# A change to a kernel

A Trainium2 kernel in raw Bass. Each change is traced through the code before it is run; then its result is given, and at the end why.

## The inputs

From the reference program:

~~~python
D_MODEL = 1024
BATCH = 1
SEQ = 512
DEPTH = 2
DEC_BATCH = 1
DEC_SEQ = 32
PAST_LEN = 512
CHUNK = 64
Q_BLOCK = 128
N_EVEN = (DEPTH + 1) // 2
N_ODD = DEPTH // 2
A_WIDTH = D_MODEL // 2
A_QK_DIM = 64
A_V_DIM = 2 * A_QK_DIM
A_HEADS = A_WIDTH // A_V_DIM
B_WIDTH = D_MODEL // 2
B_DK = 128
B_HEADS = B_WIDTH // B_DK
B_DV = B_WIDTH // B_HEADS
C_WIDTH = D_MODEL
C_DK = 128
C_DV = 128
C_HEADS = C_WIDTH // C_DK
CONV_W = 4
D_FF = 2816
EVEN_PROJ = 3 * A_WIDTH + 4 * B_WIDTH
ODD_PROJ = 4 * C_WIDTH + 2 * C_HEADS
NORM_EPS = 1e-6
DIFF_NORM_EPS = 1e-5
kernel_name = 'hybrid_streaming_encoder_step'
~~~

## The kernel

This version passes the check below. Parts that the changes do not touch are left out, as marked.

~~~python
import math
from contextlib import ExitStack
import numpy as np
import concourse.bass as bass
from concourse import mybir
F32 = mybir.dt.float32
F32R = mybir.dt.float32r
I32 = mybir.dt.int32
ACT = mybir.ActivationFunctionType
ALU = mybir.AluOpType
AX_X = mybir.AxisListType.X
ds = bass.ds
P = 128
D = 1024
KT = D // P
SEQ = 512
DEC = 32
T = SEQ + DEC
# ... lines 19 to 26 left out
HEADS = 4
BLK = 128
NB = SEQ // BLK
LEVELS = 7
DEC_LEVELS = 5
CONV = 4
PADT = (CONV - 1) + SEQ + (CONV - 1) + DEC
NEG = -1.0e30
# ... lines 35 to 37 left out
class Sig:
    def __init__(self, ctx, nc, name, credit=0):
        self.sem = ctx.enter_context(nc.semaphore(name))
        self.credit = credit
    def at(self, count):
        value = count + self.credit
        return max(value, 0) if isinstance(value, int) else value
    def credit_by(self, eng):
        eng.sem_inc(self.sem, self.credit)
# ... lines 47 to 54 left out
def constants():
# ... lines 56 to 64 left out
    causal = np.where(t >= s, 0.0, NEG).astype(np.float32)
# ... lines 66 to 81 left out
class Overlay:
    def __init__(self, nc, start, end):
        self.nc, self.at, self.end = nc, start, end
    def buf(self, name, shape, dt=F32):
        size = 4 * int(np.prod(shape[1:]))
        where = self.at
        self.at += (size + 31) // 32 * 32
        assert self.at <= self.end, f"{name}: {self.at - self.end} bytes too many"
        return self.nc.alloc_sbuf_tensor_at(name, shape, dt, offset=where)
def program(nc, io, stop_after=None):
    with ExitStack() as ctx:
        build(nc, ctx, io)
def build(nc, ctx, io):
    def sb(name, shape, dt=F32):
        return ctx.enter_context(nc.sbuf_tensor(name, shape, dt))
    passed = {eng.engine: ctx.enter_context(nc.semaphore(f"passed_{name}"))
              for name, eng in (("act", nc.scalar), ("pool", nc.gpsimd), ("dve", nc.vector), ("pe", nc.tensor))}
    def set_apart(eng):
        eng.sem_inc(passed[eng.engine], 1)
    def sig(name, credit=0):
        return Sig(ctx, nc, name, credit)
# ... lines 103 to 109 left out
    ident = sb("ident", [P, P])
# ... lines 111 to 116 left out
    ps = ctx.enter_context(nc.psum_tensor("ps", [P, 8, 512], F32))
# ... lines 118 to 132 left out
    arena = Overlay(nc, base.at, top)
# ... lines 134 to 147 left out
    mixer = Overlay(nc, arena.at, top)
# ... lines 149 to 185 left out
    dv = Overlay(nc, mixer.at, top)
    db = dv.buf("db", [P, 24, T])
    dtail = dv.buf("dtail", [P, 24, 6])
    wab = dv.buf("wab", [P, KT, 16])
    wabh = dv.buf("wabh", [P, KT, 16], F32R)
    wabl = dv.buf("wabl", [P, KT, 16], F32R)
# ... lines 192 to 194 left out
    gcol = dv.buf("gcol", [P, NB + 1, 8])
    gamc = dv.buf("gamc", [P, NB + 1, 8])
    ngamc = dv.buf("ngamc", [P, NB + 1, 8])
    betac = dv.buf("betac", [P, NB + 1, 8])
    nexpa = dv.buf("nexpa", [P, 8])
    dv_in = Overlay(nc, dv.at, top)
# ... lines 201 to 236 stand in the diff
    raw_loaded = [sig(f"raw_loaded{s}") for s in range(2)]
    hi_done = sig("hi_done", 2)
    lo_done = sig("lo_done", 2)
    unit_done = sig("unit_done", 2)
# ... lines 241 to 259 left out
    gate_scaled = sig("gate_scaled", 2)
    gate_silu = sig("gate_silu")
    gate_rstd = sig("gate_rstd")
    h_made = sig("h_made", 2)
# ... lines 264 to 267 left out
    proj_out = sig("proj_out", 4)
# ... lines 269 to 279 left out
    kv_t = sig("kv_t", 1)
    kn_ready = sig("kn_ready")
    vn_ready = sig("vn_ready")
    kv_stored = sig("kv_stored", 16)
    sc_psum = sig("sc_psum", 1)
    biased = sig("biased", 2)
# ... lines 286 to 290 left out
    pt_psum = sig("pt_psum", 2)
    pt_copied = sig("pt_copied", 2)
    o_psum = sig("o_psum", 2)
    o_copied = sig("o_copied", 2)
# ... lines 295 to 298 left out
    hg_q = sig("hg_q", 1)
# ... lines 300 to 302 left out
    hg_s = sig("hg_s", 2)
# ... lines 304 to 306 left out
    hg_oc = sig("hg_oc", 1)
    hg_up = sig("hg_up", 1)
    hg_state = sig("hg_state", 1)
    hg_stored = sig("hg_stored")
    ab_loaded = sig("ab_loaded")
# ... lines 312 to 317 left out
    gam_sum = sig("gam_sum")
    pre_ready = sig("pre_ready")
    tap0 = sig("tap0", 2)
    tap = sig("tap")
    conv_done = sig("conv_done", 2)
# ... lines 323 to 327 left out
    dl_tables = sig("dl_tables")
    dl_state_in = sig("dl_state_in")
# ... lines 330 to 356 stand in the diff
    tail_stored = sig("tail_stored")
    y_scaled = sig("y_scaled")
# ... lines 359 to 366 left out
    def split_hi(act, u, slot, kt=KT):
        act.wait_ge(raw_loaded[slot].sem, raw_loaded[slot].at(8 * (u - slot) + 16))
        set_apart(act)
        act.wait_ge(unit_done.sem, unit_done.at(u - 1))
        set_apart(act)
        nc.scalar.activation(wh[slot][:, 0:kt, :], raw[slot][:, 0:kt, :], ACT.Copy).then_inc(hi_done.sem, 1)
    def split_lo(dve, u, slot, kt=KT):
        dve.wait_ge(hi_done.sem, hi_done.at(u + 1))
        nc.vector.tensor_tensor(wl[slot][:, 0:kt, :], raw[slot][:, 0:kt, :], wh[slot][:, 0:kt, :].bitcast(F32),
                                ALU.subtract).then_inc(lo_done.sem, 1)
# ... lines 377 to 565 left out
    def stream_plain(sp, u0, w, n_pairs, col=lambda j: 2 * UW * j):
# ... lines 567 to 599 left out
    def head_norm_act(act, g, src, work, src_ready, col, dst0, eps_i):
# ... lines 601 to 603 left out
        nc.scalar.activation(work.rearrange("p h (a b) -> p (h a) b", a=2), ps[:, :, 0:TH], ACT.Sqrt,
                             scale=1.0 / P, bias=eps[:, eps_i:eps_i + 1]).then_inc(gn_rms.sem, 1)
# ... lines 606 to 617 left out
    def head_norm_dve(dve, g, src, work, col, dst0, gate=None):
# ... lines 619 to 644 left out
    def att_act(act):
# ... lines 646 to 656 left out
        with act.Fori(0, HEADS) as h:
# ... lines 658 to 681 left out
            def exps(b):
# ... lines 683 to 688 left out
                for m in range(2):
                    ins = nc.scalar.activation(sc[b % 2][:, m, 0:width(b)], sc[b % 2][:, m, 0:width(b)], ACT.Exp,
                                               bias=smax[b % 2][:, 2 + m:3 + m], accum_out=smax[b % 2][:, 4 + m:5 + m])
# ... lines 692 to 719 left out
    def att_dve(dve):
        proj_dve(dve, U_EVEN, 0, 1, 3, lambda i: tile(att, i))
        dve.wait_ge(at_tables.sem, at_tables.at(48))
        with dve.Fori(0, HEADS) as h:
# ... lines 724 to 748 left out
            def combine(b):
                dve.wait_ge(p_exp.sem, p_exp.at(5 * h + b + 1))
                p, w, c0 = b % 2, width(b), 14 * h + 3 * b
# ... lines 752 to 862 left out
    class HBlock:
        def __init__(self, i):
            self.dec = i is None
            self.blocks = (0,) if self.dec else (0, 1)
            self.n = DEC if self.dec else BLK
            self.levels = DEC_LEVELS if self.dec else LEVELS
            self.ev0 = 2 * H_EV if self.dec else H_EV * i
            self.lv0 = 4 * LEVELS if self.dec else 2 * LEVELS * i
            self.blk0 = NB if self.dec else 2 * i
            self.state = hstate[1] if self.dec else hstate[0]
        def ev(self, lev, a):
            return self.ev0 + len(self.blocks) * lev + a + 1
        def lv(self, l, a):
            return self.lv0 + len(self.blocks) * l + a + 1
        def tokens(self, buf, c0, a):
            if self.dec:
                return buf[:, c0:c0 + HEADS, SEQ:T]
            return buf[:, c0:c0 + HEADS, ds((self.blk0 + a) * BLK, BLK)]
# ... lines 881 to 920 left out
    def hgrn_block_dve(dve, hg):
# ... lines 922 to 929 left out
        for l in range(hg.levels):
            half = 1 << l
            for a in hg.blocks:
# ... lines 933 to 943 left out
                mask = hmask[0:n, l * HEADS * 64:(l + 1) * HEADS * 64].rearrange("p (h t) -> p h t", h=HEADS)[:, :, 0:n // 2]
# ... lines 945 to 1033 left out
    def hgrn_dve(dve):
# ... lines 1035 to 1042 left out
        for h in range(HEADS):
            nc.vector.tensor_scalar(hb[:, 4 + h, :], hb[:, 4 + h, :], hlb[:, 8 + h:9 + h], hlb[:, 4 + h:5 + h],
                                    ALU.mult, ALU.add).then_inc(hg_prep.sem, 1)
        for h in range(HEADS):
            dve.wait_ge(hg_prep.sem, hg_prep.at(3 + h))
            nc.vector.tensor_scalar(kbuf[:, h, :], hb[:, 4 + h, :], -1.0, 1.0, ALU.mult, ALU.add).then_inc(hg_prep.sem, 1)
# ... lines 1049 to 1057 left out
    def hgrn_pe(pe):
        pe.wait_ge(gn_rms.sem, gn_rms.at(1))
        proj_pe(pe, U_EVEN + 6, 12, 1, 4)
        pe.wait_ge(proj_out.sem, proj_out.at(28))
# ... lines 1062 to 1065 left out
        head_norm_pe(pe, 1, hb[:, 4:8, :], lambda e: (e.wait_ge(hg_oc.sem, hg_oc.at(NB + 1)), e.wait_ge(hg_state.sem, hg_state.at(10))))
    I_ODD = 28
    GB = NB + 1
    TOK0 = [b * P for b in range(NB)] + [T - P]
    def gates_pe(pe, n):
# ... lines 1071 to 1073 left out
        for b in range(GB):
            t0 = TOK0[b]
            for k in range(KT):
                for a, (r, w) in enumerate(((xh, wabh), (xl, wabh), (xh, wabl))):
                    ins = nc.tensor.matmul(ps[:, 0, 16 * b:16 * b + 16], r[:, k, t0:t0 + P], w[:, k, :],
                                           start=k == 0 and a == 0, stop=k == KT - 1 and a == 2)
            ins = nc.tensor.transpose(ps[:, 1, b:b + 1], rstd[0:1, t0:t0 + P], ident[0:1, 0:1])
            if b == GB - 1:
# ... lines 1082 to 1088 stand in the diff
        act.wait_ge(gt.sem, gt.at(3))
        nc.scalar.activation(gz[:, :, :, 2], gz[:, :, :, 1], ACT.Exp)
        nc.scalar.activation(nexpa[:], adt[:, 0:8], ACT.Exp).then_inc(gta.sem, 1)
        act.wait_ge(gt.sem, gt.at(4))
        nc.scalar.activation(gz[:, :, :, 4], gz[:, :, :, 3], ACT.Ln).then_inc(gta.sem, 1)
        nc.scalar.activation(betac[:], gate_n[:, :, 8:16], ACT.Sigmoid).then_inc(gta.sem, 1)
    def gates_dve(dve):
        dve.wait_ge(ab_hi.sem, ab_hi.at(1))
        nc.vector.tensor_tensor(wabl[:], wab[:], wabh[:].bitcast(F32), ALU.subtract).then_inc(ab_lo.sem, 1)
        dve.wait_ge(ab_psum.sem, ab_psum.at(1))
        nc.vector.memset(gate_n[:], 0.0)
        nc.vector.memset(gcol[:], 0.0)
        nc.vector.tensor_copy(lcol[:, 0:GB], ps[:, 1, 0:GB]).then_inc(gt.sem, 1)
        dve.wait_ge(gt.sem, gt.at(1))
        for b in range(GB):
            src, dst = (slice(0, P), slice(0, P)) if b < NB else (slice(P - DEC, P), slice(0, DEC))
            ins = nc.vector.tensor_scalar(gate_n[dst, b, :], ps[src, 0, 16 * b:16 * b + 16], lcol[src, b:b + 1], None, ALU.mult)
        ins.then_inc(gt.sem, 1)
        dve.wait_ge(gt.sem, gt.at(2))
        nc.vector.tensor_tensor(gz[:, :, :, 0], gate_n[:, :, 0:8], adt[:, 8:16].unsqueeze(1).broadcast_to([P, GB, 8]), ALU.add).then_inc(rs_psum.sem, 1)
# ... lines 1109 to 1111 left out
        nc.vector.tensor_scalar(gz[:, :, :, 3], gz[:, :, :, 2], 1.0, None, ALU.add).then_inc(gt.sem, 1)
        dve.wait_ge(gta.sem, gta.at(2))
        dve.wait_ge(gt.sem, gt.at(4))
        nc.vector.tensor_scalar(gz[:, :, :, 5], gz[:, :, :, 3], -1.0, 1.0e-8, ALU.add, ALU.max).then_inc(gt.sem, 1)
# ... lines 1116 to 1121 left out
        nc.vector.scalar_tensor_tensor(out=gz[:, :, :, 2], in0=gz[:, :, :, 0], scalar=0.0, in1=gz[:, :, :, 4], op0=ALU.max, op1=ALU.add).then_inc(gt.sem, 1)
        dve.wait_ge(gt.sem, gt.at(9))
        for b, n in [(b, P) for b in range(NB)] + [(NB, DEC)]:
            ins = nc.vector.scalar_tensor_tensor(out=gcol[0:n, b, :], in0=gz[0:n, b, :, 2], scalar=-1.0, in1=nexpa[0:n, :], op0=ALU.mult, op1=ALU.mult)
        ins.then_inc(gt.sem, 1)
        dve.wait_ge(gam_sum.sem, gam_sum.at(1))
        nc.vector.tensor_copy(gamc[:], ps[:, 0, 0:8 * GB].rearrange("p (b h) -> p b h", b=GB)).then_inc(gt.sem, 1)
        dve.wait_ge(gt.sem, gt.at(11))
# ... lines 1130 to 1136 stand in the diff
        nc.vector.memset(pre[1][:, 0:3], 0.0)
        dve.wait_ge(rstd_ready.sem, rstd_ready.at(n + 1))
        u0 = U_ODD
        with dve.Fori(0, 6) as j:
            for s in range(2):
                split_lo(dve, u0 + 2 * j + s + 1, 1 - s)
                for c in range(2):
# ... lines 1144 to 1146 left out
                    else:
                        dve.wait_ge(unit_done.sem, unit_done.at(u0 + 2 * j + s + 1))
                    dve.wait_ge(tap0.sem, tap0.at(i - 1))
                    p = 2 * s + c
                    nc.vector.tensor_tensor(pre[c][:, 3:3 + TH], ps[:, 2 * p, 0:TH], rstd[:, 0:TH], ALU.mult)
                    nc.vector.tensor_tensor(pre[c][:, 3 + TH:3 + SEQ], ps[:, 2 * p + 1, 0:SEQ - TH], rstd[:, TH:SEQ], ALU.mult)
                    nc.vector.tensor_copy(pre[c][:, 3 + SEQ:6 + SEQ], cols[:, ds(7 * KT + 4 + 7 * i, 3)])
                    nc.vector.tensor_tensor(pre[c][:, 6 + SEQ:PADT], ps[:, 2 * p + 1, SEQ - TH:TH], rstd[:, SEQ:T], ALU.mult).then_inc(proj_out.sem, 1)
                    dve.wait_ge(proj_out.sem, proj_out.at(I_ODD + i + 1))
# ... lines 1156 to 1158 left out
                    for r in range(1, CONV):
                        if r == 1:
                            dve.wait_ge(tap0.sem, tap0.at(i + 1))
                        else:
                            dve.wait_ge(tap.sem, tap.at(3 * i + r - 1))
                        nc.vector.scalar_tensor_tensor(out=cacc[c][:], in0=pre[c][:, r:r + PADT - 3], scalar=conv_col(i, r),
                                                       in1=cacc[c][:], op0=ALU.mult, op1=ALU.add).then_inc(tap.sem, 1)
# ... lines 1166 to 1174 left out
    def conv_act(act):
        u0 = U_ODD
        with act.Fori(0, 6) as j:
            for s in range(2):
                split_hi(act, u0 + 2 * j + s + 1, 1 - s)
                for c in range(2):
# ... lines 1181 to 1190 left out
                    nc.scalar.activation(out[:, SEQ:T], cacc[c][:, SEQ + 3:SEQ + 3 + DEC], ACT.Silu).then_inc(conv_done.sem, 1)
        proj_act(act, u0 + 12, 2)
        act.wait_ge(proj_out.sem, proj_out.at(I_ODD + 32))
# ... lines 1194 to 1196 left out
    def l2_act(act):
# ... lines 1198 to 1201 left out
        act.wait_ge(conv_done.sem, conv_done.at(24))
        act.wait_ge(proj_out.sem, proj_out.at(I_ODD + 32))
        square(0)
        for m in range(4):
            act.wait_ge(l2_psum.sem, l2_psum.at(m + 1))
            set_apart(act)
            nc.scalar.activation(l2w[m % 2][:].rearrange("p h (a b) -> p (h a) b", a=2), ps[:, :, 0:TH], ACT.Sqrt,
                                 scale=1.0, bias=eps[:, 0:1]).then_inc(l2_rt.sem, 1)
# ... lines 1210 to 1219 left out
    def l2_dve(dve):
        for m in range(4):
            dve.wait_ge(l2_rt.sem, l2_rt.at(m + 1))
            nc.vector.reciprocal(l2w[m % 2][:], l2w[m % 2][:]).then_inc(l2_step.sem, 1)
            dve.wait_ge(l2_step.sem, l2_step.at(2 * m + 1))
            t = l2_tiles(m).rearrange("p h t -> p (h t)")
# ... lines 1226 to 1426 stand in the diff
        act.wait_ge(tail_psum.sem, tail_psum.at(1))
        nc.scalar.activation(tail_rows[:].rearrange("p (a b) -> p a b", a=6), ps[0:6, 0:6, :], ACT.Copy).then_inc(tail_copied.sem, 1)
# ... lines 1429 to 1431 left out
        act.wait_ge(dl_stored.sem, dl_stored.at(64))
        act.wait_ge(tail_stored.sem, tail_stored.at(32))
    def odd_dve(dve, n):
# ... lines 1435 to 1459 stand in the diff
        proj_pe(pe, U_ODD, I_ODD, n, 8)
# ... lines 1461 to 1472 stand in the diff
        pe.wait_ge(gn_rms.sem, gn_rms.at(4))
        for i in range(24):
            ins = nc.tensor.transpose(ps[0:6, i // 4, (i % 4) * P:(i % 4 + 1) * P], dtail[:, i, :], ident[:])
        ins.then_inc(tail_psum.sem, 1)
        pe.wait_ge(tail_copied.sem, tail_copied.at(1))
    def load_pe(pe):
        pe.wait_ge(vec_loaded.sem, vec_loaded.at(16 * VECS))
        pe.wait_ge(consts_set.sem, consts_set.at(1))
        for m in range(KT):
            nc.tensor.transpose(ps[:, 6, 7 * m:7 * m + 7], rows_gain[:, m * P:(m + 1) * P], ident[0:7, 0:7])
        for m in range(24):
            nc.tensor.transpose(ps[:, 6, 7 * (KT + m):7 * (KT + m) + 7], rows_conv[:, m * P:(m + 1) * P], ident[0:7, 0:7])
        for m in range(4):
            nc.tensor.transpose(ps[:, 6, LB + 2 * m:LB + 2 * m + 2], rows_lb[:, m * P:(m + 1) * P], ident[0:2, 0:2])
        nc.tensor.transpose(ps[:, 6, G3:G3 + 3], rows_g3[:], ident[0:3, 0:3]).then_inc(cols_psum.sem, 1)
        nc.tensor.matmul(ps[:, 7, 0:272], ones[0:1, :], row_lam[:], start=True, stop=True).then_inc(lam_psum.sem, 1)
        pe.wait_ge(in_loaded.sem, in_loaded.at(32))
        for m in range(KT):
# ... lines 1491 to 1494 left out
            nc.tensor.transpose(ps[:, 2 * s + 1, 0:DEC], xnat_dec[:, m * P:(m + 1) * P],
                                ident[0:DEC, 0:DEC]).then_inc(xt_done.sem, 1)
        pe.wait_ge(lam_step.sem, lam_step.at(1))
    def load_dve(dve):
# ... lines 1499 to 1501 left out
        for m in range(KT):
# ... lines 1503 to 1505 left out
            nc.vector.tensor_copy(x[:, m, SEQ:T], ps[:, 2 * s + 1, 0:DEC]).then_inc(x_ready.sem, 1)
# ... lines 1507 to 1536 left out
    def output_pe(pe):
        pe.wait_ge(y_scaled.sem, y_scaled.at(KT))
# ... lines 1539 to 1558 left out
    def _(sp):
# ... lines 1560 to 1566 left out
        stream_plain(sp, U_ODD, io["odd_w_in"][0], 8)
        stream_plain(sp, U_ODD + 16, io["odd_w_out"][0], 2)
# ... lines 1569 to 1575 stand in the diff
            for r, name in enumerate(("ffn1_norm", "mix_norm", "ffn2_norm")):
                act.dma_start(rows_gain[3 * l + r:3 * l + r + 1, :], io[name][l:l + 1, :]).then_inc(vec_loaded.sem, 16)
# ... lines 1578 to 1588 left out
        for m in range(KT):
            feed_act(act, 0, m, m % 2)
        act.wait_ge(lam_step.sem, lam_step.at(3))
        nc.scalar.activation(lamv[:, 2:4], lamv[:, 0:2], ACT.Exp).then_inc(lam_exp.sem, 1)
# ... lines 1593 to 1610 left out
        out_act(act, U_FFN[3] + 2 * FJ, OUT_PARTS, 6, True)
# ... lines 1612 to 1618 stand in the diff
        att_pool(pool)
# ... lines 1620 to 1627 left out
        ffn_in_pool(pool, 3, 5)
# ... lines 1629 to 1635 stand in the diff
        nc.vector.memset(ones[:], 1.0).then_inc(consts_set.sem, 1)
# ... lines 1637 to 1655 left out
        out_dve(dve, U_FFN[3] + 2 * FJ, 5, OUT_PARTS, 6, 0.5, True)
# ... lines 1657 to 1663 stand in the diff
        ffn_in_pe(pe, 0, 0)
# ... lines 1665 to 1695 left out
    io = {name: nc.dram_tensor(name, a.shape, mybir.dt.from_np(a.dtype), kind="ExternalInput").ap()
          for name, a in arrays.items()}
# ... lines 1698 to 1701 left out
~~~

## The check

Each version is built for the chip and then run in the instruction-level simulator with its race detector on. The run must end, and the outputs must be finite and agree with the reference within bounds. A version can fail by a data race, a semaphore race, a deadlock, NaN or inf, wrong values, a read of memory that it has not written, or a refusal by the build. The simulator fills memory that was never written with NaN and refuses most reads of bytes that still belong to an earlier tile. The race detector takes semaphore waits and drains, with what follows from them, as order. Queue order serves between TensorE's matmuls and transposes, except in the row-tile case below; on another engine it does not order a compute instruction's write after an earlier compute instruction's read, whatever the distance. It also counts as data races, when nothing orders them, two engines on one PSUM bank and 32-partition quadrant, reads included; two matmuls from different row tiles of one tiling mode into one bank and quadrant; and two Pool instructions in which different Q7 cores both read or both write the same 16 partitions, the cores being counted from each operand's start partition. A wait on an engine's compute instruction covers its earlier compute instructions. Most reads of SBUF or PSUM bytes last written under another tensor's name are refused, padding included.

## Change 1, to the kernel above

~~~diff
--- before.py
+++ after.py
@@ -201,36 +201,32 @@
     pre = [dv_in.buf(f"pre{s}", [P, PADT]) for s in range(2)]
     cacc = [dv_in.buf(f"cacc{s}", [P, PADT - 3]) for s in range(2)]
     dv_blk = Overlay(nc, dv.at, top)
-    dstate = [dv_blk.buf(f"dstate{s}", [P, HEADS, P]) for s in range(2)]
-    dlev = dv_blk.buf("dlev", [P, LEVELS, P])
+    dm = Overlay(nc, arena.at + KT * T * 4, mixer.at)
+    causal = dm.buf("causal", [P, P])
+    tri = dm.buf("tri", [P, P])
+    dlev = dm.buf("dlev", [P, LEVELS, P])
     gate_at = Overlay(nc, arena.at, top)
     dgate = gate_at.buf("dgate", [P, KT, T])
     l2 = Overlay(nc, norm_at.at, norm_end)
     l2w = [l2.buf(f"l2w{s}", [P, HEADS, T]) for s in range(2)]
     dw_ = Overlay(nc, norm_at.at, norm_end)
-    blockbuf = lambda name: dw_.buf(name, [P, HEADS, BLK])
-    kst = blockbuf("kst")
-    vst = blockbuf("vst")
-    gst = blockbuf("gst")
-    egam = blockbuf("egam")
-    dW = blockbuf("dW")
-    dBT = blockbuf("dBT")
-    dBl = [blockbuf(f"dBl{s}") for s in range(2)]
-    dQK = blockbuf("dQK")
-    dX = blockbuf("dX")
-    dU = blockbuf("dU")
-    dZ = blockbuf("dZ")
-    dkt = blockbuf("dkt")
-    dqt = blockbuf("dqt")
-    dvn = blockbuf("dvn")
-    dkn = blockbuf("dkn")
+    both = lambda where, name: [where.buf(f"{name}{g}", [P, HEADS, BLK]) for g in range(2)]
+    gst = both(dw_, "gst")
+    egam = both(dw_, "egam")
+    dW = both(dw_, "dW")
+    dBT = both(dw_, "dBT")
+    dBl = [both(dw_, f"dBl{s}_") for s in range(2)]
+    dX = both(dw_, "dX")
+    dU = both(dw_, "dU")
+    dZ = both(dm, "dZ")
+    dvn = both(dm, "dvn")
+    dkn = both(dm, "dkn")
+    sdec = both(dv_blk, "sdec")
+    sprompt = both(dv_blk, "sprompt")
     dr, dvv = dX, dZ
-    causal = dw_.buf("causal", [P, P])
-    tri = dw_.buf("tri", [P, P])
-    kcoef = dw_.buf("kcoef", [P, HEADS])
+    kcoef = [dw_.buf(f"kcoef{g}", [P, HEADS]) for g in range(2)]
     tail = Overlay(nc, norm_at.at, norm_end)
     tail_rows = tail.buf("tail_rows", [6, 3 * D])
-    tri0 = dv_in.buf("tri0", [P, P])
     final = Overlay(nc, arena.at, top)
     yt = final.buf("yt", [P, KT, T])
     yout = [final.buf(f"yout{s}", [P, D]) for s in range(2)]
@@ -330,27 +326,30 @@
     dl_staged = sig("dl_staged")
     dl_gam = sig("dl_gam")
     dl_kk = sig("dl_kk")
-    dl_vk = sig("dl_vk", 1)
+    dl_vt = sig("dl_vt")
+    dl_kt = sig("dl_kt")
+    dl_vn = sig("dl_vn")
     dl_eg = sig("dl_eg")
     dl_w1 = sig("dl_w1")
     dl_w2 = sig("dl_w2")
     dl_w3 = sig("dl_w3")
     dl_bt = sig("dl_bt")
-    dl_kq = sig("dl_kq", 1)
-    dl_nat = sig("dl_nat", 1)
+    dl_qk = sig("dl_qk")
+    dl_kq = sig("dl_kq")
+    dl_nat = sig("dl_nat")
     dl_mask = sig("dl_mask")
     dl_z = sig("dl_z")
     dl_zc = sig("dl_zc")
     dl_xz = sig("dl_xz")
-    dl_xu = sig("dl_xu", 1)
+    dl_xu = sig("dl_xu")
     dl_ks = sig("dl_ks")
-    dl_r = sig("dl_r", 1)
+    dl_r = sig("dl_r")
     dl_vp = sig("dl_vp")
-    dl_v = sig("dl_v", 1)
-    dl_o = sig("dl_o", 1)
-    dl_oc = sig("dl_oc", 1)
+    dl_v = sig("dl_v")
+    dl_o = sig("dl_o")
+    dl_oc = sig("dl_oc")
     dl_up = sig("dl_up")
-    dl_s = sig("dl_s", 1)
+    dl_s = sig("dl_s")
     dl_stored = sig("dl_stored")
     tail_psum = sig("tail_psum")
     tail_copied = sig("tail_copied")
@@ -1082,7 +1081,9 @@
                 ins.then_inc(ab_psum.sem, 1)
     def gates_act(act):
         act.dma_start(wab[:], io["odd_w_in"][0, :, 4 * D:4 * D + 16].rearrange("(k p) n -> p k n", p=P)).then_inc(ab_loaded.sem, 16)
-        act.dma_start(tri0[:], io["c_tri"]).then_inc(ab_loaded.sem, 16)
+        act.dma_start(tri[:], io["c_tri"]).then_inc(ab_loaded.sem, 16)
+        act.dma_start(causal[:], io["c_causal"]).then_inc(dl_tables.sem, 16)
+        act.dma_start(dlev[:], io["c_levels"]).then_inc(dl_tables.sem, 16)
         act.wait_ge(ab_loaded.sem, ab_loaded.at(32))
         nc.scalar.activation(wabh[:], wab[:], ACT.Copy).then_inc(ab_hi.sem, 1)
     def gates_act_2(act):
@@ -1130,7 +1131,7 @@
         nc.vector.tensor_scalar(ngamc[:], gamc[:], -1.0, None, ALU.mult).then_inc(gt.sem, 1)
     def gates_pe_2(pe):
         pe.wait_ge(gt.sem, gt.at(10))
-        nc.tensor.matmul(ps[:, 0, 0:8 * GB], tri0[:], gcol[:].rearrange("p b h -> p (b h)"), start=True, stop=True).then_inc(gam_sum.sem, 1)
+        nc.tensor.matmul(ps[:, 0, 0:8 * GB], tri[:], gcol[:].rearrange("p b h -> p (b h)"), start=True, stop=True).then_inc(gam_sum.sem, 1)
         pe.wait_ge(gt.sem, gt.at(12))
     def conv_dve(dve, n):
         nc.vector.memset(pre[0][:, 0:3], 0.0)
@@ -1226,201 +1227,214 @@
             nc.vector.scalar_tensor_tensor(out=t, in0=t, scalar=P ** -0.5 if m % 2 == 0 else 1.0,
                                            in1=l2w[m % 2][:].rearrange("p h t -> p (h t)"), op0=ALU.mult, op1=ALU.mult).then_inc(l2_step.sem, 1)
     class DBlock:
-        def __init__(self, g, b):
-            self.g, self.dec = g, b is None
-            self.b = NB if self.dec else b
+        def __init__(self, b):
+            self.b, self.dec = b, b == NB
             self.n = DEC if self.dec else BLK
             self.levels = DEC_LEVELS if self.dec else LEVELS
-            self.t = GB * g + self.b
-            self.lv = 33 * g + LEVELS * self.b
-            self.lz = 28 * g + (LEVELS - 1) * self.b
-            self.state = dstate[1] if self.dec else dstate[0]
-        def tokens(self, kind):
-            c0 = 8 * kind + HEADS * self.g
-            if self.dec:
-                return db[:, c0:c0 + HEADS, SEQ:T]
-            return db[:, c0:c0 + HEADS, ds(self.b * BLK, BLK)]
-        def col(self, buf, h, rows=None):
-            return buf[0:self.n, ds(self.b, 1) if not self.dec else slice(NB, GB), self.g * HEADS + h:self.g * HEADS + h + 1].rearrange("p a h -> p (a h)")
-        def cols4(self, buf):
-            return buf[:, ds(self.b, 1) if not self.dec else slice(NB, GB), self.g * HEADS:(self.g + 1) * HEADS].rearrange("p a h -> p (a h)")
-    def bank(i, n, rows=P):
-        return ps[0:rows, i, 0:HEADS * n].rearrange("p (h t) -> p h t", h=HEADS)
+            self.state = sdec if self.dec else sprompt
+        def e(self, g):
+            return 2 * self.b + g + 1
+        def before(self, g):
+            return self.e(g) - 2
+        def lev(self, l, g):
+            return 2 * LEVELS * self.b + 2 * l + g + 1
+        def lez(self, l, g):
+            return 2 * (LEVELS - 1) * self.b + 2 * (l - 1) + g + 1
+        def tokens(self, kind, g):
+            c0 = 8 * kind + HEADS * g
+            return db[:, c0:c0 + HEADS, self.b * BLK:self.b * BLK + self.n]
+        def col(self, buf, g, h):
+            return buf[0:self.n, self.b, g * HEADS + h:g * HEADS + h + 1]
+        def cols4(self, buf, g):
+            return buf[:, self.b, g * HEADS:(g + 1) * HEADS]
+    GROUPS = range(2)
+    def bank(g, i, n, rows=P):
+        return ps[0:rows, 4 * g + i, 0:HEADS * n].rearrange("p (h t) -> p h t", h=HEADS)
     def delta_act(act, dl):
-        n, t = dl.n, dl.t
-        act.wait_ge(dl_vk.sem, dl_vk.at(t))
-        set_apart(act)
-        act.wait_ge(dl_kq.sem, dl_kq.at(t))
-        set_apart(act)
-        nc.scalar.activation(gst[:], dl.cols4(gcol).unsqueeze(2).broadcast_to([P, HEADS, BLK]), ACT.Copy)
-        nc.scalar.activation(kst[:, :, 0:n], dl.tokens(1), ACT.Copy)
-        nc.scalar.activation(vst[:, :, 0:n], dl.tokens(2), ACT.Copy).then_inc(dl_staged.sem, 1)
-        act.wait_ge(dl_gam.sem, dl_gam.at(t + 1))
-        set_apart(act)
-        act.wait_ge(dl_s.sem, dl_s.at(t))
-        set_apart(act)
-        act.wait_ge(dl_w1.sem, dl_w1.at(t + 1))
-        set_apart(act)
-        nc.scalar.activation(egam[:, :, 0:n], bank(2, n), ACT.Exp).then_inc(dl_eg.sem, 1)
-        for h in range(HEADS):
-            nc.scalar.activation(dW[0:n, h, 0:n], dW[0:n, h, 0:n], ACT.Exp, bias=dl.col(ngamc, h))
-        nc.scalar.activation(kcoef[0:n, :], kcoef[0:n, :], ACT.Exp).then_inc(dl_w2.sem, 1)
-        act.wait_ge(dl_vk.sem, dl_vk.at(t + 1))
-        set_apart(act)
-        nc.scalar.activation(dvn[0:n], bank(3, P, n), ACT.Copy)
-        act.wait_ge(dl_w3.sem, dl_w3.at(t + 1))
-        set_apart(act)
-        for h in range(HEADS):
-            ins = nc.scalar.activation(dkn[0:n, h, :], bank(4, P, n)[:, h, :], ACT.Copy, scale=kcoef[0:n, h:h + 1])
-        ins.then_inc(dl_nat.sem, 1)
+        n = dl.n
+        for g in GROUPS:
+            act.wait_ge(dl_gam.sem, dl_gam.at(dl.before(g)))
+            nc.scalar.activation(gst[g][:], dl.cols4(gcol, g).unsqueeze(2).broadcast_to([P, HEADS, BLK]), ACT.Copy).then_inc(dl_staged.sem, 1)
+        for g in GROUPS:
+            act.wait_ge(dl_gam.sem, dl_gam.at(dl.e(g)))
+            act.wait_ge(dl_s.sem, dl_s.at(dl.before(g)))
+            act.wait_ge(dl_kq.sem, dl_kq.at(dl.before(g)))
+            act.wait_ge(dl_w1.sem, dl_w1.at(dl.e(g)))
+            nc.scalar.activation(egam[g][:, :, 0:n], bank(g, 2, n), ACT.Exp).then_inc(dl_eg.sem, 1)
+            for h in range(HEADS):
+                nc.scalar.activation(dW[g][0:n, h, 0:n], dW[g][0:n, h, 0:n], ACT.Exp, bias=dl.col(ngamc, g, h))
+            nc.scalar.activation(kcoef[g][0:n, :], kcoef[g][0:n, :], ACT.Exp).then_inc(dl_w2.sem, 1)
+        for g in GROUPS:
+            act.wait_ge(dl_vt.sem, dl_vt.at(dl.e(g)))
+            nc.scalar.activation(dvn[g][0:n], bank(g, 3, P, n), ACT.Copy).then_inc(dl_vn.sem, 1)
+        for g in GROUPS:
+            act.wait_ge(dl_kt.sem, dl_kt.at(dl.e(g)))
+            act.wait_ge(dl_w3.sem, dl_w3.at(dl.e(g)))
+            for h in range(HEADS):
+                ins = nc.scalar.activation(dkn[g][0:n, h, :], bank(g, 3, P, n)[:, h, :], ACT.Copy, scale=kcoef[g][0:n, h:h + 1])
+            ins.then_inc(dl_nat.sem, 1)
         for l in range(1, dl.levels):
-            act.wait_ge(dl_z.sem, dl_z.at(dl.lv + l + 1))
-            set_apart(act)
-            nc.scalar.activation(dZ[0:n, :, 0:n], bank(0, n, n), ACT.Copy).then_inc(dl_zc.sem, 1)
-        act.wait_ge(dl_vp.sem, dl_vp.at(t + 1))
-        set_apart(act)
-        nc.scalar.activation(dvv[0:n], bank(4, P, n), ACT.Copy).then_inc(dl_v.sem, 1)
-        act.wait_ge(dl_o.sem, dl_o.at(t + 1))
-        set_apart(act)
-        nc.scalar.activation(dl.tokens(0), bank(6, n), ACT.Copy).then_inc(dl_oc.sem, 1)
+            for g in GROUPS:
+                act.wait_ge(dl_z.sem, dl_z.at(dl.lev(l, g)))
+                nc.scalar.activation(dZ[g][0:n, :, 0:n], bank(g, 0, n, n), ACT.Copy).then_inc(dl_zc.sem, 1)
+        for g in GROUPS:
+            act.wait_ge(dl_vp.sem, dl_vp.at(dl.e(g)))
+            nc.scalar.activation(dvv[g][0:n], bank(g, 0, P, n), ACT.Copy).then_inc(dl_v.sem, 1)
+        for g in GROUPS:
+            act.wait_ge(dl_o.sem, dl_o.at(dl.e(g)))
+            nc.scalar.activation(dl.tokens(0, g), bank(g, 1, n), ACT.Copy).then_inc(dl_oc.sem, 1)
     def delta_pool(pool, dl):
-        n, t = dl.n, dl.t
-        pool.wait_ge(dl_eg.sem, dl_eg.at(t + 1))
-        set_apart(pool)
-        pool.wait_ge(dl_staged.sem, dl_staged.at(t + 1))
-        set_apart(pool)
-        pool.wait_ge(dl_o.sem, dl_o.at(t))
-        set_apart(pool)
-        nc.gpsimd.tensor_tensor(dkt[:, :, 0:n], kst[:, :, 0:n], egam[:, :, 0:n], ALU.mult)
-        nc.gpsimd.tensor_tensor(dqt[:, :, 0:n], dl.tokens(0), egam[:, :, 0:n], ALU.mult).then_inc(dl_kq.sem, 1)
-        pool.wait_ge(dl_bt.sem, dl_bt.at(t + 1))
-        set_apart(pool)
-        for l in range(dl.levels):
+        n = dl.n
+        def mask(l, g):
             if l == 0:
-                pool.wait_ge(dl_xu.sem, dl_xu.at(dl.lv))
-                set_apart(pool)
+                pool.wait_ge(dl_bt.sem, dl_bt.at(dl.e(g)))
+                if dl.b:
+                    pool.wait_ge(dl_z.sem, dl_z.at(dl.lev(-1, g)))
             if l >= 2:
-                pool.wait_ge(dl_z.sem, dl_z.at(dl.lv + l - 1))
-                set_apart(pool)
+                pool.wait_ge(dl_z.sem, dl_z.at(dl.lev(l - 2, g)))
             if l == 2:
-                pool.wait_ge(dl_xu.sem, dl_xu.at(dl.lv + 1))
-                set_apart(pool)
-            nc.gpsimd.tensor_tensor(dBl[l % 2][0:n, :, 0:n], dBT[0:n, :, 0:n],
+                pool.wait_ge(dl_xu.sem, dl_xu.at(dl.lev(0, g)))
+            nc.gpsimd.tensor_tensor(dBl[l % 2][g][0:n, :, 0:n], dBT[g][0:n, :, 0:n],
                                     dlev[0:n, l:l + 1, 0:n].broadcast_to([n, HEADS, n]), ALU.mult).then_inc(dl_mask.sem, 1)
+        for l in range(2):
+            for g in GROUPS:
+                mask(l, g)
+        for g in GROUPS:
+            pool.wait_ge(dl_eg.sem, dl_eg.at(dl.e(g)))
+            pool.wait_ge(dl_kt.sem, dl_kt.at(dl.e(g)))
+            nc.gpsimd.tensor_tensor(dl.tokens(1, g), dl.tokens(1, g), egam[g][:, :, 0:n], ALU.mult)
+            nc.gpsimd.tensor_tensor(dl.tokens(0, g), dl.tokens(0, g), egam[g][:, :, 0:n], ALU.mult).then_inc(dl_kq.sem, 1)
+        for l in range(2, dl.levels):
+            for g in GROUPS:
+                mask(l, g)
     def delta_dve(dve, dl):
-        n, t = dl.n, dl.t
-        dve.wait_ge(dl_gam.sem, dl_gam.at(t + 1))
-        dve.wait_ge(dl_nat.sem, dl_nat.at(t))
-        nc.vector.tensor_tensor(dW[0:n, :, 0:n], bank(2, n, n), causal[0:n, 0:n].unsqueeze(1).broadcast_to([n, HEADS, n]), ALU.add)
-        nc.vector.tensor_tensor(kcoef[0:n, :], bank(2, n, n)[:, :, n - 1], dl.cols4(gamc)[0:n], ALU.subtract).then_inc(dl_w1.sem, 1)
-        dve.wait_ge(dl_w2.sem, dl_w2.at(t + 1))
-        for h in range(HEADS):
-            nc.vector.tensor_scalar(dW[0:n, h, 0:n], dW[0:n, h, 0:n], dl.col(betac, h), None, ALU.mult)
-        nc.vector.tensor_tensor(kcoef[0:n, :], kcoef[0:n, :], dl.cols4(betac)[0:n], ALU.mult).then_inc(dl_w3.sem, 1)
-        dve.wait_ge(dl_kk.sem, dl_kk.at(t + 1))
-        dve.wait_ge(dl_w3.sem, dl_w3.at(t + 1))
-        nc.vector.tensor_tensor(dQK[0:n, :, 0:n], bank(1, n, n), dW[0:n, :, 0:n], ALU.mult)
-        nc.vector.tensor_tensor(dBT[0:n, :, 0:n], bank(0, n, n), dW[0:n, :, 0:n], ALU.mult).then_inc(dl_bt.sem, 1)
+        n = dl.n
+        for g in GROUPS:
+            dve.wait_ge(dl_gam.sem, dl_gam.at(dl.e(g)))
+            dve.wait_ge(dl_nat.sem, dl_nat.at(dl.before(g)))
+            nc.vector.tensor_tensor(dW[g][0:n, :, 0:n], bank(g, 2, n, n), causal[0:n, 0:n].unsqueeze(1).broadcast_to([n, HEADS, n]), ALU.add)
+            nc.vector.tensor_tensor(kcoef[g][0:n, :], bank(g, 2, n, n)[:, :, n - 1], dl.cols4(gamc, g)[0:n], ALU.subtract).then_inc(dl_w1.sem, 1)
+        for g in GROUPS:
+            dve.wait_ge(dl_w2.sem, dl_w2.at(dl.e(g)))
+            nc.vector.tensor_tensor(dW[g][0:n, :, 0:n], dW[g][0:n, :, 0:n], dl.cols4(betac, g)[0:n].unsqueeze(2).broadcast_to([n, HEADS, n]), ALU.mult)
+            nc.vector.tensor_tensor(kcoef[g][0:n, :], kcoef[g][0:n, :], dl.cols4(betac, g)[0:n], ALU.mult).then_inc(dl_w3.sem, 1)
+            dve.wait_ge(dl_kk.sem, dl_kk.at(dl.e(g)))
+            dve.wait_ge(dl_w3.sem, dl_w3.at(dl.e(g)))
+            nc.vector.tensor_tensor(dBT[g][0:n, :, 0:n], bank(g, 0, n, n), dW[g][0:n, :, 0:n], ALU.mult).then_inc(dl_bt.sem, 1)
+            nc.vector.tensor_tensor(dW[g][0:n, :, 0:n], bank(g, 1, n, n), dW[g][0:n, :, 0:n], ALU.mult).then_inc(dl_qk.sem, 1)
         eye = ident[0:n, 0:n].unsqueeze(1).broadcast_to([n, HEADS, n])
-        for l in range(dl.levels):
-            if l == 0:
-                dve.wait_ge(dl_mask.sem, dl_mask.at(dl.lv + 1))
-                nc.vector.tensor_tensor(dU[0:n, :, 0:n], eye, dBl[0][0:n, :, 0:n], ALU.subtract)
-                dve.wait_ge(dl_z.sem, dl_z.at(dl.lv + 1))
-                nc.vector.tensor_tensor(dX[0:n, :, 0:n], eye, bank(0, n, n), ALU.subtract).then_inc(dl_xu.sem, 1)
-                continue
-            dve.wait_ge(dl_xz.sem, dl_xz.at(dl.lz + l))
-            dve.wait_ge(dl_xu.sem, dl_xu.at(dl.lv + l))
-            if l < dl.levels - 1:
-                nc.vector.tensor_tensor(dX[0:n, :, 0:n], dX[0:n, :, 0:n], bank(1, n, n), ALU.subtract)
-            nc.vector.tensor_tensor(dU[0:n, :, 0:n], dU[0:n, :, 0:n], bank(2, n, n), ALU.subtract).then_inc(dl_xu.sem, 1)
-        dve.wait_ge(dl_ks.sem, dl_ks.at(t + 1))
-        dve.wait_ge(dl_nat.sem, dl_nat.at(t + 1))
-        nc.vector.tensor_tensor(dr[0:n], dvn[0:n], bank(3, P, n), ALU.subtract).then_inc(dl_r.sem, 1)
-        dve.wait_ge(dl_up.sem, dl_up.at(t + 1))
-        dve.wait_ge(dl_eg.sem, dl_eg.at(t + 1))
-        for h in range(HEADS):
-            ins = nc.vector.scalar_tensor_tensor(out=dl.state[:, h, :], in0=dl.state[:, h, :], scalar=egam[:, h, n - 1:n],
-                                                 in1=bank(7, P)[:, h, :], op0=ALU.mult, op1=ALU.add)
-        ins.then_inc(dl_s.sem, 1)
+        for g in GROUPS:
+            dve.wait_ge(dl_mask.sem, dl_mask.at(dl.lev(0, g)))
+            nc.vector.tensor_tensor(dU[g][0:n, :, 0:n], eye, dBl[0][g][0:n, :, 0:n], ALU.subtract)
+            dve.wait_ge(dl_z.sem, dl_z.at(dl.lev(0, g)))
+            nc.vector.tensor_tensor(dX[g][0:n, :, 0:n], eye, bank(g, 0, n, n), ALU.subtract).then_inc(dl_xu.sem, 1)
+        for l in range(1, dl.levels):
+            for g in GROUPS:
+                dve.wait_ge(dl_xz.sem, dl_xz.at(dl.lez(l, g)))
+                dve.wait_ge(dl_xu.sem, dl_xu.at(dl.lev(l - 1, g)))
+                if l < dl.levels - 1:
+                    nc.vector.tensor_tensor(dX[g][0:n, :, 0:n], dX[g][0:n, :, 0:n], bank(g, 1, n, n), ALU.subtract)
+                nc.vector.tensor_tensor(dU[g][0:n, :, 0:n], dU[g][0:n, :, 0:n], bank(g, 2, n, n), ALU.subtract).then_inc(dl_xu.sem, 1)
+        for g in GROUPS:
+            dve.wait_ge(dl_ks.sem, dl_ks.at(dl.e(g)))
+            dve.wait_ge(dl_vn.sem, dl_vn.at(dl.e(g)))
+            nc.vector.tensor_tensor(dr[g][0:n], dvn[g][0:n], bank(g, 3, P, n), ALU.subtract).then_inc(dl_r.sem, 1)
+        for g in GROUPS:
+            dve.wait_ge(dl_up.sem, dl_up.at(dl.e(g)))
+            dve.wait_ge(dl_eg.sem, dl_eg.at(dl.e(g)))
+            for h in range(HEADS):
+                ins = nc.vector.scalar_tensor_tensor(out=dl.state[g][:, h, :], in0=dl.state[g][:, h, :], scalar=egam[g][:, h, n - 1:n],
+                                                     in1=bank(g, 2, P)[:, h, :], op0=ALU.mult, op1=ALU.add)
+            ins.then_inc(dl_s.sem, 1)
     def delta_pe(pe, dl):
-        n, t = dl.n, dl.t
-        pe.wait_ge(dl_staged.sem, dl_staged.at(t + 1))
-        pe.wait_ge(dl_xu.sem, dl_xu.at(dl.lv))
-        for h in range(HEADS):
-            ins = nc.tensor.matmul(bank(2, n)[:, h, :], gst[0:n, h, :], tri[0:n, 0:n], start=True, stop=True)
-        ins.then_inc(dl_gam.sem, 1)
-        for h in range(HEADS):
-            nc.tensor.matmul(bank(0, n, n)[:, h, :], kst[:, h, 0:n], kst[:, h, 0:n], start=True, stop=True)
-            ins = nc.tensor.matmul(bank(1, n, n)[:, h, :], kst[:, h, 0:n], dl.tokens(0)[:, h, :], start=True, stop=True)
-        ins.then_inc(dl_kk.sem, 1)
-        pe.wait_ge(dl_r.sem, dl_r.at(t))
-        pe.wait_ge(dl_v.sem, dl_v.at(t))
-        for h in range(HEADS):
-            nc.tensor.transpose(bank(3, P, n)[:, h, :], vst[:, h, 0:n], ident[:])
-            ins = nc.tensor.transpose(bank(4, P, n)[:, h, :], kst[:, h, 0:n], ident[:])
-        ins.then_inc(dl_vk.sem, 1)
-        pe.wait_ge(dl_w1.sem, dl_w1.at(t + 1))
-        pe.wait_ge(dl_eg.sem, dl_eg.at(t + 1))
-        for l in range(dl.levels):
-            pe.wait_ge(dl_mask.sem, dl_mask.at(dl.lv + l + 1))
-            if l == 0:
-                pe.wait_ge(dl_bt.sem, dl_bt.at(t + 1))
-            else:
-                pe.wait_ge(dl_xu.sem, dl_xu.at(dl.lv + l))
+        n = dl.n
+        for g in GROUPS:
+            pe.wait_ge(dl_staged.sem, dl_staged.at(dl.e(g)))
+            pe.wait_ge(dl_s.sem, dl_s.at(dl.before(g)))
             for h in range(HEADS):
-                ins = nc.tensor.matmul(bank(0, n, n)[:, h, :], dBl[l % 2][0:n, h, 0:n],
-                                       dX[0:n, h, 0:n] if l else ident[0:n, 0:n], start=True, stop=True)
+                ins = nc.tensor.matmul(bank(g, 2, n)[:, h, :], gst[g][0:n, h, :], tri[0:n, 0:n], start=True, stop=True)
+            ins.then_inc(dl_gam.sem, 1)
+        for g in GROUPS:
+            pe.wait_ge(dl_v.sem, dl_v.at(dl.before(g)))
+            pe.wait_ge(dl_oc.sem, dl_oc.at(dl.before(g)))
+            for h in range(HEADS):
+                nc.tensor.matmul(bank(g, 0, n, n)[:, h, :], dl.tokens(1, g)[:, h, :], dl.tokens(1, g)[:, h, :], start=True, stop=True)
+                ins = nc.tensor.matmul(bank(g, 1, n, n)[:, h, :], dl.tokens(1, g)[:, h, :], dl.tokens(0, g)[:, h, :], start=True, stop=True)
+            ins.then_inc(dl_kk.sem, 1)
+        for g in GROUPS:
+            pe.wait_ge(dl_r.sem, dl_r.at(dl.before(g)))
+            for h in range(HEADS):
+                ins = nc.tensor.transpose(bank(g, 3, P, n)[:, h, :], dl.tokens(2, g)[:, h, :], ident[:])
+            ins.then_inc(dl_vt.sem, 1)
+        for g in GROUPS:
+            pe.wait_ge(dl_vn.sem, dl_vn.at(dl.e(g)))
+            for h in range(HEADS):
+                ins = nc.tensor.transpose(bank(g, 3, P, n)[:, h, :], dl.tokens(1, g)[:, h, :], ident[:])
+            ins.then_inc(dl_kt.sem, 1)
+        for g in GROUPS:
+            pe.wait_ge(dl_bt.sem, dl_bt.at(dl.e(g)))
+            pe.wait_ge(dl_mask.sem, dl_mask.at(dl.lev(0, g)))
+            for h in range(HEADS):
+                ins = nc.tensor.transpose(bank(g, 0, n, n)[:, h, :], dBl[0][g][0:n, h, 0:n], ident[0:n, 0:n])
             ins.then_inc(dl_z.sem, 1)
-            if l == 0:
-                continue
-            pe.wait_ge(dl_zc.sem, dl_zc.at(dl.lz + l))
+        for g in GROUPS:
+            pe.wait_ge(dl_w1.sem, dl_w1.at(dl.e(g)))
+            pe.wait_ge(dl_eg.sem, dl_eg.at(dl.e(g)))
+            pe.wait_ge(dl_qk.sem, dl_qk.at(dl.e(g)))
+        for l in range(1, dl.levels):
+            for g in GROUPS:
+                pe.wait_ge(dl_mask.sem, dl_mask.at(dl.lev(l, g)))
+                pe.wait_ge(dl_xu.sem, dl_xu.at(dl.lev(l - 1, g)))
+                for h in range(HEADS):
+                    ins = nc.tensor.matmul(bank(g, 0, n, n)[:, h, :], dBl[l % 2][g][0:n, h, 0:n], dX[g][0:n, h, 0:n], start=True, stop=True)
+                ins.then_inc(dl_z.sem, 1)
+            if l == dl.levels - 2:
+                for g in GROUPS:
+                    pe.wait_ge(dl_kq.sem, dl_kq.at(dl.e(g)))
+                    pe.wait_ge(dl_nat.sem, dl_nat.at(dl.e(g)))
+                    for h in range(HEADS):
+                        ins = nc.tensor.matmul(bank(g, 3, P, n)[:, h, :], dl.tokens(1, g)[:, h, :], dl.state[g][:, h, :], start=True, stop=True)
+                    ins.then_inc(dl_ks.sem, 1)
+            for g in GROUPS:
+                pe.wait_ge(dl_zc.sem, dl_zc.at(dl.lez(l, g)))
+                for h in range(HEADS):
+                    if l < dl.levels - 1:
+                        nc.tensor.matmul(bank(g, 1, n, n)[:, h, :], dU[g][0:n, h, 0:n], dZ[g][0:n, h, 0:n], start=True, stop=True)
+                    ins = nc.tensor.matmul(bank(g, 2, n, n)[:, h, :], dZ[g][0:n, h, 0:n], dU[g][0:n, h, 0:n], start=True, stop=True)
+                ins.then_inc(dl_xz.sem, 1)
+        for g in GROUPS:
+            pe.wait_ge(dl_r.sem, dl_r.at(dl.e(g)))
+            pe.wait_ge(dl_xu.sem, dl_xu.at(dl.lev(dl.levels - 1, g)))
             for h in range(HEADS):
-                if l < dl.levels - 1:
-                    nc.tensor.matmul(bank(1, n, n)[:, h, :], dU[0:n, h, 0:n], dZ[0:n, h, 0:n], start=True, stop=True)
-                ins = nc.tensor.matmul(bank(2, n, n)[:, h, :], dZ[0:n, h, 0:n], dU[0:n, h, 0:n], start=True, stop=True)
-            ins.then_inc(dl_xz.sem, 1)
-        pe.wait_ge(dl_s.sem, dl_s.at(t))
-        pe.wait_ge(dl_kq.sem, dl_kq.at(t + 1))
-        pe.wait_ge(dl_nat.sem, dl_nat.at(t + 1))
-        for h in range(HEADS):
-            ins = nc.tensor.matmul(bank(3, P, n)[:, h, :], dkt[:, h, 0:n], dl.state[:, h, :], start=True, stop=True)
-        ins.then_inc(dl_ks.sem, 1)
-        pe.wait_ge(dl_r.sem, dl_r.at(t + 1))
-        pe.wait_ge(dl_xu.sem, dl_xu.at(dl.lv + dl.levels))
-        for h in range(HEADS):
-            ins = nc.tensor.matmul(bank(4, P, n)[:, h, :], dU[0:n, h, 0:n], dr[0:n, h, :], start=True, stop=True)
-        ins.then_inc(dl_vp.sem, 1)
-        pe.wait_ge(dl_oc.sem, dl_oc.at(t))
-        pe.wait_ge(dl_v.sem, dl_v.at(t + 1))
-        for h in range(HEADS):
-            nc.tensor.matmul(bank(6, n)[:, h, :], dl.state[:, h, :], dqt[:, h, 0:n], start=True, stop=False)
-            ins = nc.tensor.matmul(bank(6, n)[:, h, :], dvv[0:n, h, :], dQK[0:n, h, 0:n], start=False, stop=True)
-        ins.then_inc(dl_o.sem, 1)
-        for h in range(HEADS):
-            ins = nc.tensor.matmul(bank(7, P)[:, h, :], dkn[0:n, h, :], dvv[0:n, h, :], start=True, stop=True)
-        ins.then_inc(dl_up.sem, 1)
+                ins = nc.tensor.matmul(bank(g, 0, P, n)[:, h, :], dU[g][0:n, h, 0:n], dr[g][0:n, h, :], start=True, stop=True)
+            ins.then_inc(dl_vp.sem, 1)
+        for g in GROUPS:
+            pe.wait_ge(dl_v.sem, dl_v.at(dl.e(g)))
+            for h in range(HEADS):
+                nc.tensor.matmul(bank(g, 1, n)[:, h, :], dl.state[g][:, h, :], dl.tokens(0, g)[:, h, :], start=True, stop=False)
+                ins = nc.tensor.matmul(bank(g, 1, n)[:, h, :], dvv[g][0:n, h, :], dW[g][0:n, h, 0:n], start=False, stop=True)
+            ins.then_inc(dl_o.sem, 1)
+            for h in range(HEADS):
+                ins = nc.tensor.matmul(bank(g, 2, P)[:, h, :], dkn[g][0:n, h, :], dvv[g][0:n, h, :], start=True, stop=True)
+            ins.then_inc(dl_up.sem, 1)
     def odd_act(act, n):
         gates_act(act)
         gates_act_2(act)
         conv_act(act)
         l2_act(act)
         act.wait_ge(l2_step.sem, l2_step.at(8))
-        for dst, name in ((dlev[:], "c_levels"), (causal[:], "c_causal"), (tri[:], "c_tri")):
-            act.dma_start(dst, io[name]).then_inc(dl_tables.sem, 16)
         sd = io["state_delta"][0, 0].rearrange("h d e -> d h e")
         for g in range(2):
-            act.wait_ge(dl_stored.sem, dl_stored.at(32 * g))
-            act.dma_start(dstate[1][:], sd[:, 4 * g:4 * g + 4, :]).then_inc(dl_state_in.sem, 16)
-            if g == 0:
-                act.wait_ge(dl_tables.sem, dl_tables.at(48))
-            with act.Fori(0, NB) as b:
-                delta_act(act, DBlock(g, b))
-            act.wait_ge(dl_s.sem, dl_s.at(GB * g + NB))
-            act.dma_start(io["delta_prompt"][0, 0].rearrange("h d e -> d h e")[:, 4 * g:4 * g + 4, :], dstate[0][:]).then_inc(dl_stored.sem, 16)
-            delta_act(act, DBlock(g, None))
-            act.wait_ge(dl_s.sem, dl_s.at(GB * g + GB))
-            act.dma_start(io["delta_sample"][0, 0].rearrange("h d e -> d h e")[:, 4 * g:4 * g + 4, :], dstate[1][:]).then_inc(dl_stored.sem, 16)
+            act.dma_start(sdec[g][:], sd[:, 4 * g:4 * g + 4, :]).then_inc(dl_state_in.sem, 16)
+        for b in range(NB):
+            delta_act(act, DBlock(b))
+        act.wait_ge(dl_s.sem, dl_s.at(2 * NB))
+        for g in GROUPS:
+            act.dma_start(io["delta_prompt"][0, 0].rearrange("h d e -> d h e")[:, 4 * g:4 * g + 4, :], sprompt[g][:]).then_inc(dl_stored.sem, 16)
+        delta_act(act, DBlock(NB))
+        act.wait_ge(dl_s.sem, dl_s.at(2 * GB))
+        for g in GROUPS:
+            act.dma_start(io["delta_sample"][0, 0].rearrange("h d e -> d h e")[:, 4 * g:4 * g + 4, :], sdec[g][:]).then_inc(dl_stored.sem, 16)
         for g in range(2):
             head_norm_act(act, 2 + g, db[:, 4 * g:4 * g + 4, :], db[:, 8 + 4 * g:12 + 4 * g, :], lambda e: e.wait_ge(dl_oc.sem, dl_oc.at(2 * GB)),
                           cols[:, G3 + 2:G3 + 3], 4 * g, 0)
@@ -1435,25 +1449,22 @@
         gates_dve(dve)
         conv_dve(dve, n)
         l2_dve(dve)
-        dve.wait_ge(dl_tables.sem, dl_tables.at(48))
-        for g in range(2):
-            dve.wait_ge(dl_stored.sem, dl_stored.at(32 * g))
-            nc.vector.memset(dstate[0][:], 0.0)
-            with dve.Fori(0, NB) as b:
-                delta_dve(dve, DBlock(g, b))
-            dve.wait_ge(dl_state_in.sem, dl_state_in.at(16 * (g + 1)))
-            delta_dve(dve, DBlock(g, None))
+        dve.wait_ge(dl_tables.sem, dl_tables.at(32))
+        for g in GROUPS:
+            nc.vector.memset(sprompt[g][:], 0.0)
+        for b in range(NB):
+            delta_dve(dve, DBlock(b))
+        dve.wait_ge(dl_state_in.sem, dl_state_in.at(32))
+        delta_dve(dve, DBlock(NB))
         dve.wait_ge(gate_done.sem, gate_done.at(1))
         for g in range(2):
             head_norm_dve(dve, 2 + g, db[:, 4 * g:4 * g + 4, :], db[:, 8 + 4 * g:12 + 4 * g, :], cols[:, G3 + 2:G3 + 3], 4 * g,
                           dgate[:, 4 * g:4 * g + 4, :])
     def odd_pool(pool):
         pool.wait_ge(l2_step.sem, l2_step.at(8))
-        pool.wait_ge(dl_tables.sem, dl_tables.at(48))
-        for g in range(2):
-            with pool.Fori(0, NB) as b:
-                delta_pool(pool, DBlock(g, b))
-            delta_pool(pool, DBlock(g, None))
+        pool.wait_ge(dl_tables.sem, dl_tables.at(32))
+        for b in range(GB):
+            delta_pool(pool, DBlock(b))
     def odd_pe(pe, n):
         gates_pe(pe, n)
         gates_pe_2(pe)
@@ -1461,12 +1472,11 @@
         pe.wait_ge(proj_out.sem, proj_out.at(I_ODD + 32))
         l2_pe(pe)
         pe.wait_ge(l2_step.sem, l2_step.at(8))
-        pe.wait_ge(dl_tables.sem, dl_tables.at(48))
-        for g in range(2):
-            with pe.Fori(0, NB) as b:
-                delta_pe(pe, DBlock(g, b))
-            pe.wait_ge(dl_state_in.sem, dl_state_in.at(16 * (g + 1)))
-            delta_pe(pe, DBlock(g, None))
+        pe.wait_ge(dl_tables.sem, dl_tables.at(32))
+        for b in range(NB):
+            delta_pe(pe, DBlock(b))
+        pe.wait_ge(dl_state_in.sem, dl_state_in.at(32))
+        delta_pe(pe, DBlock(NB))
         for g in range(2):
             head_norm_pe(pe, 2 + g, db[:, 8 + 4 * g:12 + 4 * g, :],
                          lambda e: (e.wait_ge(dl_s.sem, dl_s.at(2 * GB)), e.wait_ge(gn_rms.sem, gn_rms.at(2 + g))))
@@ -1569,7 +1579,7 @@
         stream_ffn(sp, 3, io["ffn2_w_in"][1], io["ffn2_w_out"][1])
     @block.scalar
     def _(act):
-        for s in (hi_done, pt_copied, o_copied, tap0, conv_done, kv_stored, hg_oc, dl_nat, dl_oc, dl_v):
+        for s in (hi_done, pt_copied, o_copied, tap0, conv_done, kv_stored, hg_oc):
             s.credit_by(act)
         act.dma_start(ident[:], io["c_ident"]).then_inc(vec_loaded.sem, 16)
         for l in range(2):
@@ -1612,7 +1622,6 @@
         output_act(act, 6)
     @block.gpsimd
     def _(pool):
-        dl_kq.credit_by(pool)
         feed_pool(pool, 0)
         ffn_in_pool(pool, 0, 0)
         feed_pool(pool, 1)
@@ -1629,7 +1638,7 @@
         feed_pool(pool, 6)
     @block.vector
     def _(dve):
-        for s in (lo_done, gate_scaled, h_made, proj_out, biased, hg_s, hg_q, hg_state, dl_r, dl_s, dl_xu):
+        for s in (lo_done, gate_scaled, h_made, proj_out, biased, hg_s, hg_q, hg_state):
             s.credit_by(dve)
         nc.vector.memset(eps[:, 0:1], NORM_EPS)
         nc.vector.memset(eps[:, 1:2], DIFF_EPS)
@@ -1657,7 +1666,7 @@
         output_dve(dve, 6)
     @block.tensor
     def _(pe):
-        for s in (unit_done, pt_psum, o_psum, kv_t, sc_psum, hg_up, dl_o, dl_vk):
+        for s in (unit_done, pt_psum, o_psum, kv_t, sc_psum, hg_up):
             s.credit_by(pe)
         load_pe(pe)
         stats_pe(pe, 0)
~~~

### Trace

1. Hunks in order.
 - SBUF: `dstate` becomes `sdec`/`sprompt` (two each). New overlay `dm` holds `causal`, `tri`, `dlev`, `dZ`, `dvn`, `dkn`. `kst`, `vst`, `dQK`, `dkt`, `dqt` and `tri0` go.
 - Semaphores: `dl_vk` splits into `dl_vt`, `dl_kt`, `dl_vn`; `dl_qk` is new; delta credits are dropped.
 - Gates: tables are loaded early in `gates_act`; `gates_pe_2` reads `tri`.
 - `DBlock` and the four delta functions: both head groups are interleaved, with banks `4*g+i`.
 - Drivers: `Fori` becomes an unrolled `range`, table waits become 32, and state waits 32.
 - Engine preambles: the credits for the delta semaphores are removed.

2. Space. `dw_` held 16 blocks of 2048 B plus 512+512+32. It now holds gst 2, egam 2, dW 2, dBT 2, dBl 4, dX 2, dU 2 = 16 blocks plus 64, so it shrinks. `dv_blk` needs 8192 B, while `dv_in` from the same start already needs 4*2208 = 8832 B. `dm` needs 512+512+3584+6*2048 = 16896 B. Its limit `mixer.at` depends on lines left out, so the total cannot be formed.

3. What lived in the `dm` bytes before the early DMAs? The allocations in lines 134 to 185 are left out. `dm` starts 17408 B after `arena.at`, exactly past `dgate`, so it does not meet `dgate`. Nothing more is claimed.

4. Counts with no credit. `before(g)` for b=0 gives -1 and 0, and `at` clamps to 0. For b=1 it gives 1 and 2, which are the block-0 values of `e`. `lev(-1,g)` at b=1 is 14-2+g+1 = 13+g, equal to `lev(6,g)` of block 0. `lez(1,0)` at b=1 is 13, following 12 increments. At b=4 with five levels, `lev(4,1)` = 56+8+2 = 66, the last. Each increment comes from one engine in the order g0, g1, so the counts match.

5. DMA counts. `dl_tables` gets two increments of 16 and is awaited at 32; `ab_loaded` the same. `dl_state_in` gets 32, awaited at 32. `dl_stored` gets 64, awaited at 64. Every wait is for the full sum, so no partial sum can satisfy one.

6. Can the interleaving deadlock in block 0? ACT stages both gst; PE makes gam, kk and vt. DVE does w1 for g0 and g1 before any wait on `dl_w2`. ACT then gives eg and w2, then vn; PE gives kt. DVE gives bt and qk, and Pool masks l=0,1. PE gives z, DVE gives xu. Pool's kq waits only on eg and kt. At l=5, PE waits kq and nat, and neither needs a later PE step. There is no cycle.

7. In-place k and q. Pool writes `dl.tokens(1, g)` and `dl.tokens(0, g)` after `dl_kt`. The raw readers are the kk matmuls and the kt transposes, all earlier on PE and covered by that wait. The scaled readers wait on `dl_kq`. The block's columns are not read raw again.

8. Bank 3: the vt transpose waits `dl_r` of the block before; the kt transpose waits `dl_vn`; ks waits `dl_nat`. Each reader has finished before the overwrite. Bank 2: DVE reads it for w1, ACT reads it after `dl_w1`, and PE rewrites it after `dl_w1` and `dl_eg`. The next gam waits `dl_s`. Banks 0 and 1: kk waits `dl_v` and `dl_oc`; z waits `dl_bt`; the level loop waits `dl_qk`. No two engines use a bank unordered.

9. `dr` aliases `dX`, and ks now comes at l=5. Can dr overwrite dX too early? At l=6, DVE waits `dl_xz` of `lez(6,g)`, issued after PE's z matmul that reads dX, and waits `dl_xu` of `lev(5,g)`, which covers its own last dX write. Both precede dr, so the alias holds.

10. `dBT` across blocks: its write waits `dl_kk` of the new block. PE had earlier waited on every mask of the old block, so Pool's reads are finished. `dkn`: ACT waits `dl_kt`, which follows the old up matmuls. `kcoef`: DVE waits `dl_nat` of the block before. `gst`: its rewrite waits the old `dl_gam`.

11. `dW` now also carries the old `dQK`. DVE issues, for g=0, b=0:
 - `nc.vector.tensor_tensor(dBT[g]..., bank(g, 0, n, n), dW[g]..., ALU.mult).then_inc(dl_bt.sem, 1)`
 - `nc.vector.tensor_tensor(dW[g]..., bank(g, 1, n, n), dW[g]..., ALU.mult).then_inc(dl_qk.sem, 1)`

 The first reads dW[0][0:128, :, 0:128]; the second writes the same 2048 bytes per partition. What orders the write after the read? No wait stands between them. `dl_bt` reaches 1 when the first completes, but DVE never waits on `dl_bt`. The preceding waits, `dl_kk` and `dl_w3`, come before both. The old code read dW twice and wrote a separate `dQK`, so no write followed a read.

12. Could queue order or the pipeline flush serve? The check states that on an engine other than TensorE, queue order does not order a write after an earlier read, whatever the distance. The Trainium skill's VectorE page calls the flush after each op a start-to-start gap and not a data-visibility fence, and no explicit drain is issued. The in-place element order inside the second instruction concerns only that instruction. The pair is unordered, and it recurs for both groups in all five blocks.

13. Remaining place: the in-place betac multiply on `dW` follows `dl_w2`, and its result is awaited through `dl_w3`. The next block's dW write waits the new `dl_gam`, after PE's o matmuls. Both are ordered, so only the pair in step 11 is open. In `delta_pool`, the two in-place products touch different db columns and only read egam.

14. Weighing. The DVE read of dW for dBT against the unguarded write of dW is present on every schedule, from the first delta block. The values would likely be right, since the engine streams in order, but the detector should report it. The unseen arena contents are a lesser risk and would mostly give the same kind of fault. The forecast is a data race on `dW[0]`.

Verdict before the run: it fails with a data race (chance of passing: 6 in 100).

### Result

The version passed the check. It also gave the right result on a Trainium2 chip.

## Why change 1 passed

A near version failed with a data race:

~~~text
PsumBankConflict: PSUM bank conflict (core 0): Activation READ(ps) and the earlier DVE READ(ps) both use PSUM bank 2, partitions 0-31, and nothing orders them: the earlier instruction is DVE instruction #1012 and engine Activation is only synchronized with DVE instructions through #1009.
Prior Instruction I-5465 : DVE TensorTensor wait:S[dl_nat]>=0 out=[dt.float32@dW0_138_set:[[512, 128], [1, 512]]] in=[dt.float32@ps_set+1024:[[4096, 128], [1, 512]], dt.float32@causal_126_set:[[128, 128], [0, 4], [1, 128]]] op=AluOpType.add 
[cut]
~~~

From that version to this one (the hunks that bear on the fault; 5 others are left out):

~~~diff
--- before.py
+++ after.py
@@ -1264,6 +1260,6 @@
             act.wait_ge(dl_s.sem, dl_s.at(dl.before(g)))
             act.wait_ge(dl_kq.sem, dl_kq.at(dl.before(g)))
+            act.wait_ge(dl_w1.sem, dl_w1.at(dl.e(g)))
             nc.scalar.activation(egam[g][:, :, 0:n], bank(g, 2, n), ACT.Exp).then_inc(dl_eg.sem, 1)
-            act.wait_ge(dl_w1.sem, dl_w1.at(dl.e(g)))
             for h in range(HEADS):
                 nc.scalar.activation(dW[g][0:n, h, 0:n], dW[g][0:n, h, 0:n], ACT.Exp, bias=dl.col(ngamc, g, h))
~~~

The easiest place to break is PSUM bank 2 of each group. DVE reads it for `dW` and `kcoef`, ending in `.then_inc(dl_w1.sem, 1)`, and ACT reads it for `egam`. The check counts two engines on one bank and quadrant as a race, reads included; the Trainium skill's PSUM page reports wrong data on trn2 even for two colliding reads.

Here `act.wait_ge(dl_w1.sem, dl_w1.at(dl.e(g)))` stands before `nc.scalar.activation(egam[g][:, :, 0:n], bank(g, 2, n), ACT.Exp)`. In the near version it stood after it. There `dl_gam` released both readers. The message says this: ACT READ(ps) against the DVE TensorTensor that writes `dW0` from bank 2 and `causal`, DVE instruction #1012, with ACT synchronized only through #1009. The mirror order holds too: DVE's next PSUM reads in the same group, of banks 0 and 1, wait for `dl_w2`, and the next `dl_gam` waits for `dl_s`, which follows `dl_eg`.

The forecast pair, DVE reading `dW[g]` for `dBT` and then overwriting it, has no printed wait between its two instructions. The run shows that the detector accepts it; why is not shown. Both stream the same elements in the same order, which likely makes the overwrite harmless, and the chip run was right.

The trace in hindsight. Steps 11 and 12 went wrong. They took `nc.vector.tensor_tensor(dW[g][0:n, :, 0:n], bank(g, 1, n, n), dW[g][0:n, :, 0:n], ALU.mult)` after the `dBT` product as a reportable race. The missing wait was read correctly, and the stated check, taken literally, supports the claim; the run contradicts that reading for this pair.

Assumed without checking was that the rule reaches an adjacent, in-place overwrite with the identical access pattern. Step 12 also leaned on a page passage about read-after-write visibility, whereas this is a write after a read. The printed code shows the matching slices and that each instruction reads `dW` before its own write; that argues for correct values but does not by itself prove the detector's verdict.

Step 8 reached the place that really decides the near pair, with "ACT reads it after `dl_w1`". Step 6 speaks only of l=5; in the decode block, with five levels, the `dl_ks` matmuls come at l=3, and the absence of a cycle still holds. Step 14 called the race present on every schedule; the passing version has the pair, and no fault was reported.

To carry over. When two engines read one PSUM bank and quadrant after the same producer, check that waits and drains, with what follows from them, put the second reader's first access after the first reader's read. Treat an adjacent same-engine overwrite with identical slices as a weaker suspicion than a cross-engine pair only where, as here, the overwriting instruction itself reads those slices and writes them in place.
